# A change to a kernel

A Trainium2 kernel in raw Bass. Each change is traced through the code before it is run; then its result is given, and at the end why.

## The inputs

From the reference program:

~~~python
D_MODEL = 1024
BATCH = 1
SEQ = 256
DEPTH = 1
N_HEADS = 8
HEAD_DIM = 64
ATTN_WIDTH = N_HEADS * HEAD_DIM
CONV_WIDTH = D_MODEL // 2
CONV_KERNEL = 31
MOBA_BLOCK = 256
MOBA_TOPK = 3
Q_CHUNK = 64
D_FF = 4 * D_MODEL
EPS = 1e-6
IN_COLS = 3 * ATTN_WIDTH + 2 * CONV_WIDTH + 2 * D_MODEL
kernel_name = "hybrid_moba_conformer_conv_block"
_drawn_inputs = setup_inputs
def setup_inputs(seed: int = 0) -> dict:
    key = jax.random.key(seed)
    ks = jax.random.split(key, 20)
    n = jax.random.normal
    f = jnp.float32
    return {
        "x": n(ks[0], (BATCH, SEQ, D_MODEL), f),
        "g_mix": 1.0 + 0.02 * n(ks[1], (DEPTH, D_MODEL), f),
        "w_in": n(ks[2], (DEPTH, D_MODEL, IN_COLS), f) * D_MODEL ** -0.5,
        "b_glu": 0.02 * n(ks[3], (DEPTH, 2 * CONV_WIDTH), f),
        "w_dw": n(ks[4], (DEPTH, CONV_KERNEL, CONV_WIDTH), f) * CONV_KERNEL ** -0.5,
        "b_dw": 0.02 * n(ks[5], (DEPTH, CONV_WIDTH), f),
        "ln_g": 1.0 + 0.02 * n(ks[6], (DEPTH, CONV_WIDTH), f),
        "ln_b": 0.02 * n(ks[7], (DEPTH, CONV_WIDTH), f),
        "w_conv_pw": n(ks[8], (DEPTH, CONV_WIDTH, D_MODEL), f) * CONV_WIDTH ** -0.5,
        "b_conv_pw": 0.02 * n(ks[9], (DEPTH, D_MODEL), f),
        "w_attn_up": n(ks[10], (DEPTH, ATTN_WIDTH, D_MODEL), f) * ATTN_WIDTH ** -0.5,
        "w_out": n(ks[11], (DEPTH, D_MODEL, D_MODEL), f) * D_MODEL ** -0.5,
        "g_ffn": 1.0 + 0.02 * n(ks[12], (DEPTH, D_MODEL), f),
        "w_ff1": n(ks[13], (DEPTH, D_MODEL, D_FF), f) * D_MODEL ** -0.5,
        "w_ff2": n(ks[14], (DEPTH, D_FF, D_MODEL), f) * D_FF ** -0.5,
        "g_final": 1.0 + 0.02 * n(ks[15], (D_MODEL,), f),
    }
def setup_inputs(seed=0):
    import zlib
    import numpy as np
    out = dict(_drawn_inputs(seed))
    spreads = {}
    factors = {'g_mix': 6.01,
     'b_glu': 8.0,
     'b_dw': 12.966,
     'ln_g': 26.14,
     'ln_b': 26.5,
     'b_conv_pw': 18.977,
     'g_ffn': 8.832,
     'g_final': 8.102}
    for name, (base, spread) in spreads.items():
        noise = np.random.default_rng([zlib.crc32(name.encode()), seed]).standard_normal(out[name].shape)
        drawn = base * np.exp(spread * noise) if base else spread * noise
        out[name] = __import__('jax').numpy.asarray(drawn.astype(out[name].dtype))
    for name, factor in factors.items():
        out[name] = (out[name] * factor).astype(out[name].dtype)
    return out
~~~

## The kernel

This version passes the check below. Parts that the changes do not touch are left out, as marked.

~~~python
from contextlib import ExitStack
import concourse.bass as bass
from concourse import mybir
P = 128
T = 256
TT = T // P
D = 1024
KD = D // P
HEADS, HD = 8, 64
A = HEADS * HD
C = D // 2
CC = C // P
TAPS = 31
F = 4 * D
W = 512
HK = 4
# ... lines 17 to 21 left out
AHEAD = 3
AHEAD_LOOP = 2
OUT_AT = (512, 608)
SCALED = ((0, 0, 512), (1, 0, 288), (1, 288, 608))
ORDER = [3, 4, 0, 1, 2, 5, 6, 7, 8]
UG, Q, K, V, GA, GC = 1, 2, 3, 4, 5, 7
U_ATTN = 2 * len(ORDER)
U_CONV = U_ATTN + 2
U_OUT = U_CONV + 2
U_FF = U_OUT + 4
FB = F // W
U_LOOP = U_FF + 2
U_LAST = U_LOOP + 4 * (FB - 1)
UNITS = U_LAST + 2
assert U_LOOP % SLOTS == 0
S_VEC = 1
GLU_AT = {2: 0, 4: 1}
Q_BANKS = (0, 1, 4, 5)
# ... lines 40 to 53 stand in the diff
CONV += [(tap, c) for tap in range(1, 10) for c in (2, 3)]
# ... lines 55 to 61 stand in the diff
BF16 = mybir.dt.bfloat16
ALU = mybir.AluOpType
ACT = mybir.ActivationFunctionType
AX = mybir.AxisListType
V_BGLU, V_BDW, V_LNG, V_LNB, V_GFFN = 0, 8, 12, 16, 20
VROWS = 28
DW_ROWS = 112
# ... lines 69 to 74 stand in the diff
def build(nc, x, g_mix, w_in, b_glu, w_dw, b_dw, ln_g, ln_b, w_conv_pw, b_conv_pw,
          w_attn_up, w_out, g_ffn, w_ff1, w_ff2, g_final, out):
# ... lines 77 to 84 left out
    def unit_source(n):
        if n < U_ATTN:
            b, half = divmod(n, 2)
            rows = win_v[:, HK * half:HK * half + HK]
# ... lines 89 to 98 left out
        b, half = divmod(n, 2)
        col = (ORDER[0] + part) * W + b * W // 2
        return win_v[:, HK * half:HK * half + HK, col:col + W // 2]
    with ExitStack() as ctx:
        def sb(name, shape, dt=F32):
            return ctx.enter_context(nc.sbuf_tensor(name, shape, dt))
        def sem(name):
            return ctx.enter_context(nc.semaphore(name))
# ... lines 107 to 110 left out
        a_hi, a_lo = a_both[:, :, 0], a_both[:, :, 1]
        b_both = sb("b_both", [P, KD, 2, T], F32R)
        b_hi, b_lo = b_both[:, :, 0], b_both[:, :, 1]
        res = sb("res", [P, TT, D])
        nat = sb("nat", [P, TT, D])
        gates = sb("gates", [P, 2, TT, D])
# ... lines 117 to 124 stand in the diff
        conv = sb("conv", [P, CC, T])
        silu_x = sb("silu_x", [P, CC, T])
# ... lines 127 to 131 left out
        mask = sb("mask", [P, TT, P])
        zero_b = sb("zero_b", [P, W], BF16)
        first_sig = sb("first_sig", [P, 1])
# ... lines 135 to 138 left out
        rstd = sb("rstd", [P, 3 + TT, TT])
# ... lines 140 to 142 left out
        q_scale = sb("q_scale", [P, TT])
        q_neg = sb("q_neg", [P, 4])
        smax = sb("smax", [P, PAIRS, 4])
        nbias = sb("nbias", [P, PAIRS, 4])
        psums = sb("psums", [P, PAIRS, 4])
        rinv = sb("rinv", [P, PAIRS, 4])
        root = sb("root", [P, 1])
        gmix_rows = o_t[0:KD, 2, 0:P]
        vec_rows = o_t[0:VROWS, 0, 0:P]
# ... lines 152 to 159 stand in the diff
        TB, SB0 = 4, 6
        def x_chunk(k):
            bank = (4, 5, 2, 2, 3, 3, 7, 7)[k]
# ... lines 163 to 183 stand in the diff
        x_full = [sem(f"x_full{t}") for t in range(TT)]
        first_parts = [sem(f"first_parts{part}") for part in range(2)]
# ... lines 186 to 198 left out
        gmix_tr = sem("gmix_tr")
# ... lines 200 to 205 stand in the diff
        hi_made = sem("hi_made")
        lo_made = sem("lo_made")
        used = sem("used")
# ... lines 209 to 219 left out
        evac = sem("evac")
# ... lines 221 to 228 left out
        tap_added = sem("tap_added")
# ... lines 230 to 242 left out
        q_made = sem("q_made")
# ... lines 244 to 248 left out
        k_made = sem("k_made")
# ... lines 250 to 255 stand in the diff
        p_tr = sem("p_tr")
        pt_made = sem("pt_made")
        pv_done = sem("pv_done")
        rinv_made = sem("rinv_made")
        norm_made = sem("norm_made")
        ot_made = sem("ot_made")
        o_hi = sem("o_hi")
# ... lines 263 to 368 left out
        def _(act):
            act.dma_start(gmix_rows, g_mix.rearrange("l (c p) -> (l c) p", p=P)).then_inc(gmix_full, 16)
            for row, v in ((V_BGLU, b_glu), (V_BDW, b_dw), (V_LNG, ln_g), (V_LNB, ln_b), (V_GFFN, g_ffn)):
                rows = v.shape[1] // P
                act.dma_start(o_t[row:row + rows, 0, 0:P], v.rearrange("l (c p) -> (l c) p", p=P)).then_inc(vec_full, 16)
            def high(n):
                act.wait_ge(raw_full[n % SLOTS], raw_count(n))
                if n >= SLOTS:
                    act.wait_ge(used, n - SLOTS + 1)
                part = slice(0, HK) if n > 3 else slice(2, HK)
                nc.scalar.copy(w_hi[:, n % SLOTS, part], raw[:, n % SLOTS, part]).then_inc(hi_made, 1)
# ... lines 380 to 386 left out
            for pair in range(4):
# ... lines 388 to 395 left out
                if pair == 2:
                    act.wait_ge(second_full, 32)
                    nc.scalar.copy(w_hi[:, 1, 0:2], raw[:, 1, 0:2]).then_inc(second_hi, 1)
            high(1)
            act.wait_ge(third_full, 32)
            nc.scalar.copy(w_hi[:, 2, 0:2], raw[:, 2, 0:2]).then_inc(third_hi, 1)
# ... lines 402 to 407 left out
            nc.scalar.copy(w_hi[:, 3, 0:2], raw[:, 3, 0:2]).then_inc(fourth_hi, 1)
            def queries_out():
                act.wait_ge(used, 2 * Q + 2)
# ... lines 411 to 470 stand in the diff
                    i = tap - TAPS_DVE
                    for c in range(CC):
                        w = tap * CC + c
                        dst = tap_out(i - 1)[:, c] if i else conv_part[:, c]
                        nc.scalar.activation(dst, z[:, c, tap:tap + T], ACT.Copy,
                                             scale=dw[:, w:w + 1]).then_inc(tap_made if i else part_first, 1)
            def set_bias(col):
                act.wait_ge(bias_full, 16)
                for t in range(TT):
                    act.wait_ge(m_attn, 2 * col + t + 1)
                    nc.scalar.copy(ps[:, 2 * (1 - col) + t], bias_bc[:, col * W:col * W + W]).then_inc(bias_set, 1)
            for n in range(U_LOOP):
# ... lines 483 to 495 stand in the diff
                    for c in (2 * GLU_AT[n], 2 * GLU_AT[n] + 1):
                        act.wait_ge(glu_tr, c + 1)
                        nc.scalar.activation(conv[:, c], ps[:, TB + c, T:2 * T], ACT.Sigmoid,
                                             bias=vec[:, V_BGLU + CC + c:V_BGLU + CC + c + 1]).then_inc(glu_sig, 1)
# ... lines 500 to 502 left out
                    for c in (2 * GLU_AT[n], 2 * GLU_AT[n] + 1):
                        act.wait_ge(z_made, c + 1)
                        nc.scalar.activation(conv[:, c], z[:, c, 0:T], ACT.Identity, scale=dw[:, c:c + 1],
                                             bias=vec[:, V_BDW + c:V_BDW + c + 1]).then_inc(conv_first, 1)
# ... lines 507 to 509 left out
                if n == S_ROW:
                    act.wait_ge(row_tr, 1)
                    nc.scalar.copy(rstd_row[:], ps[:, SB0, 0:T]).then_inc(row_made, 1)
                if n == 2 * K + 1:
# ... lines 514 to 542 stand in the diff
                        act.wait_ge(zc_made, c // 2 + 1)
                        nc.scalar.activation(o_t[:, c], conv[:, c], ACT.Sigmoid, bias=vec[:, V_LNB + c:V_LNB + c + 1],
                                             scale=vec[:, V_LNG + c:V_LNG + c + 1]).then_inc(silu_sig, 1)
                    for half in range(2):
                        act.wait_ge(silu_made, half + 1)
                        pair = slice(2 * half, 2 * half + 2)
                        nc.scalar.copy(b_hi[:, CC + 2 * half:CC + 2 * half + 2], silu_x[:, pair]).then_inc(cz_hi, 1)
                if n in (U_CONV + 1, U_OUT):
                    col, bank = n - U_CONV - 1, (TB, SB0)[n - U_CONV - 1]
                    for t in range(TT):
                        act.wait_ge(m_tr, 2 * col + t + 1)
                        nc.scalar.copy(a_hi[:, 4 * col:4 * col + 4, t * P:t * P + P], tile_chunks(bank, t)).then_inc(m_hi, 1)
                if n in (U_OUT + 3, U_FF):
                    half = 0 if n == U_OUT + 3 else 1
                    act.wait_ge(h_tr, half + 1)
                    for c in range(4):
                        k = 4 * half + c
                        nc.scalar.activation(b_hi[:, k], chunks(2 - 2 * half)[:, c], ACT.Copy,
                                             scale=vec[:, V_GFFN + k:V_GFFN + k + 1]).then_inc(h_hi, 1)
# ... lines 562 to 579 left out
            for t in range(TT):
                for col in range(2):
                    nc.scalar.activation(ps[:, 2 * t + col], res[:, t, col * W:col * W + W], ACT.Copy,
                                         scale=ms[:, 1, t:t + 1]).then_inc(sums_set, 1)
# ... lines 584 to 610 left out
            def scaled_out(t, at):
                act.wait_ge(rstd_made, 3 + t)
                act.wait_ge(y_scaled, 2 + 3 * t)
                nc.scalar.activation(res[:, t, at:D], gates[:, 0, t, at:D], ACT.Copy,
                                     scale=rstd[:, 3 + t, 0:1]).then_inc(out_made_act, 1)
# ... lines 616 to 627 left out
        def _(dve):
            def low(n):
                dve.wait_ge(hi_made, n + 1)
                nc.vector.tensor_tensor(w_lo[:, n % SLOTS], raw[:, n % SLOTS], w_hi[:, n % SLOTS].bitcast(F32),
                                        ALU.subtract).then_inc(lo_made, 1)
# ... lines 633 to 667 left out
            nc.vector.tensor_scalar(ms[:, 0], sq_sum[:, 0, 0:TT], 1.0 / D, EPS, ALU.mult, ALU.add).then_inc(ms_made, 1)
# ... lines 669 to 672 left out
            def conv_products(step, part=slice(None)):
                for m in conv_share(step)[part]:
                    tap, c = CONV[m]
                    if tap == 1:
                        dve.wait_ge(conv_first, c + 1)
                    else:
                        dve.wait_ge(conv_step, conv_before(m) + 1)
# ... lines 680 to 699 stand in the diff
                    dve.wait_ge(q_cross, half + 1)
                    part = qk_t[:, 0, 2 * half:2 * half + 2]
                    nc.vector.tensor_tensor(part, ps[:, bank:bank + 2, 0:T], part, ALU.add).then_inc(q_made, 1)
            def keys_sum():
                dve.wait_ge(row_made, 1)
                row = rstd_row[:].rearrange("p (c t) -> p c t", c=1).to_broadcast([P, 2, T])
                for half in range(2):
                    bank = K_BANKS[2 * half]
                    dve.wait_ge(k_cross, half + 1)
                    part = qk_t[:, 1, 2 * half:2 * half + 2]
                    nc.vector.tensor_tensor(part, ps[:, bank:bank + 2, 0:T], part, ALU.add).then_inc(k_sum, 1)
# ... lines 711 to 714 left out
            def inverse(p):
                dve.wait_ge(exp_made, p + 1)
                nc.vector.reciprocal(rinv[:, p], psums[:, p]).then_inc(rinv_made, 1)
# ... lines 718 to 722 left out
            for n in range(U_LOOP):
                if n in GLU_AT:
                    dve.wait_ge(vec_made, 2)
                    for c in (2 * GLU_AT[n], 2 * GLU_AT[n] + 1):
                        dve.wait_ge(glu_sig, c + 1)
                        nc.vector.scalar_tensor_tensor(out=z[:, c, PAD:PAD + T], in0=ps[:, TB + c, 0:T],
                                                       scalar=vec[:, V_BGLU + c:V_BGLU + c + 1], in1=conv[:, c],
                                                       op0=ALU.add, op1=ALU.mult).then_inc(z_made, 1)
                    dve.wait_ge(z_made, 2 * GLU_AT[n] + 2)
                    dve.wait_ge(const_made, 4)
                if n == S_QSCALE:
                    dve.wait_ge(rstd_made, 1)
                    nc.vector.tensor_scalar(q_scale[:], rstd[:, 0, 0:TT], SCALE, None, ALU.mult).then_inc(q_scaled, 1)
# ... lines 736 to 745 stand in the diff
                    nc.vector.tensor_tensor(conv[:], conv[:], conv_part, ALU.add).then_inc(conv_made, 1)
                if n == S_LN:
                    dve.wait_ge(conv_tr, 1)
                    for t in range(TT):
                        nc.vector.bn_stats(stats[:, t], ps[:, TB + t]).then_inc(ln_chain, 1)
# ... lines 751 to 755 left out
                    nc.vector.tensor_scalar(ln_var[:], mean_var[:, :, 1], EPS, None, ALU.add).then_inc(ms_made, 1)
                if n == S_SILU:
# ... lines 758 to 763 left out
                    for half in range(2):
                        dve.wait_ge(zc_made, half + 1)
                        for c in (2 * half, 2 * half + 1):
                            nc.vector.tensor_scalar(silu_x[:, c], conv[:, c], vec[:, V_LNG + c:V_LNG + c + 1],
                                                    vec[:, V_LNB + c:V_LNB + c + 1], ALU.mult, ALU.add).then_inc(silu_lin, 1)
                    for half in range(2):
# ... lines 770 to 772 left out
                        nc.vector.tensor_tensor(silu_x[:, pair], silu_x[:, pair], o_t[:, pair], ALU.mult).then_inc(silu_made, 1)
                    for half in range(2):
                        pair = slice(2 * half, 2 * half + 2)
                        dve.wait_ge(cz_hi, half + 1)
                        nc.vector.tensor_tensor(b_lo[:, CC + 2 * half:CC + 2 * half + 2], silu_x[:, pair],
                                                b_hi[:, CC + 2 * half:CC + 2 * half + 2].bitcast(F32),
                                                ALU.subtract).then_inc(cz_lo, 1)
# ... lines 780 to 786 stand in the diff
                                                gates[:, 0, t, col * W:col * W + W], ALU.mult).then_inc(m_attn, 1)
                if n in (U_CONV + 1, U_OUT):
                    col, bank = n - U_CONV - 1, (TB, SB0)[n - U_CONV - 1]
# ... lines 790 to 814 left out
                if n in (U_OUT + 2, U_OUT + 3):
                    col = n - U_OUT - 2
                    for t in range(TT):
                        tile_products(n, t)
                        part = res[:, t, col * W:col * W + W]
                        nc.vector.tensor_tensor(part, ps[:, 2 * (1 - col) + t], part, ALU.add).then_inc(res2, 1)
                if n == U_FF:
                    dve.wait_ge(sq_made, 2 * TT)
                    nc.vector.tensor_scalar(ms[:, 1], sq_sum[:, 1, 0:TT], 1.0 / D, EPS, ALU.mult, ALU.add).then_inc(ms_made, 1)
                    dve.wait_ge(ms_made, 3)
                    nc.vector.reciprocal(rsq[:], ms[:, 1]).then_inc(rsq_made, 1)
                if n == S_QSUM:
# ... lines 827 to 843 stand in the diff
                                            ALU.subtract).then_inc(o_lo, 1)
            def hidden_sum(crosses):
                for half in range(2):
                    pair = slice(2 * half, 2 * half + 2)
                    dve.wait_ge(cross_made, crosses + (half + 1))
                    nc.vector.tensor_tensor(hid[:, pair], ps[:, TB + 2 * half:TB + 2 * half + 2, 0:T], hid[:, pair],
                                            ALU.add).then_inc(sum_made, 1)
            def hidden_square(blocks):
                dve.wait_ge(sum_made, blocks * 2)
                nc.vector.scalar_tensor_tensor(out=hid_sq, in0=hid, scalar=0.0, in1=hid, op0=ALU.max,
                                               op1=ALU.mult).then_inc(square_made, 1)
# ... lines 855 to 906 left out
            nc.vector.reciprocal(rstd[:, 4, 0:1], root[:]).then_inc(rstd_made, 1)
            final_scale(1)
        @block.tensor
        def _(pe):
            def transpose(dst, src):
                return nc.tensor.transpose(dst, src, ident[0:src.shape[0], 0:src.shape[0]])
            def products(slot, k, hi, lo, bank, t, start, stop, seeded=False):
                dst = ps[:, bank]
                tok = slice(t * P, t * P + P)
                nc.tensor.matmul(dst, lo[:, tok], w_hi[:, slot, k], start=start, stop=False, skip_group_check=seeded)
                nc.tensor.matmul(dst, hi[:, tok], w_hi[:, slot, k], start=False, stop=False, skip_group_check=seeded)
                return nc.tensor.matmul(dst, hi[:, tok], w_lo[:, slot, k], start=False, stop=stop, skip_group_check=seeded)
# ... lines 919 to 933 stand in the diff
            pe.wait_ge(zero_made, 1)
            for _ in range(WARM):
                nc.tensor.matmul(ps[:, 0], zero_b[:, 0:P], zero_b[:], start=True, stop=True)
            pe.wait_ge(ident_made, 1)
            pe.wait_ge(gmix_full, 16)
            transpose(ps[:, SB0, 0:KD], gmix_rows).then_inc(gmix_tr, 1)
# ... lines 940 to 989 left out
            for k in (2, 3):
# ... lines 991 to 1026 stand in the diff
                    for part in range(2):
                        for t in range(TT):
                            col = hb * W + part * (W // 2) + c % 2 * P
                            last = transpose(ps[:, TB + c, part * T + t * P:part * T + t * P + P], nat[:, t, col:col + P])
                    last.then_inc(glu_tr, 1)
            def turned(n, banks):
                weights(n)
                for c in range(CC):
                    if n == 2 * Q and c == 2:
                        pe.wait_ge(z_made, 2)
                    if n == 2 * K and c == 2:
                        pe.wait_ge(z_made, CC)
# ... lines 1039 to 1043 left out
                    for k in range(HK):
                        kk = HK * (n % 2) + k
                        last = nc.tensor.matmul(ps[:, banks[c], 0:T], w_lo[:, n % SLOTS, k, cols], a_hi[:, kk],
                                                start=False, stop=kk == KD - 1)
                    if n == 2 * Q and c == 1:
                        glu_transposed(GLU_AT[n])
# ... lines 1050 to 1056 stand in the diff
                last.then_inc(conv_tr, 1)
# ... lines 1058 to 1072 stand in the diff
                    pe.wait_ge(fourth_lo, 1)
# ... lines 1074 to 1082 stand in the diff
                if n == S_ROW:
                    pe.wait_ge(rstd_made, 1)
                    pe.wait_ge(vec_made, 1)
# ... lines 1086 to 1102 stand in the diff
                for t in range(TT):
                    transpose(ps[:, SB0, t * P:t * P + P], mean_var[:, t, 0:1].to_broadcast([P, P]))
                for t in range(TT):
                    last = transpose(ps[:, SB0, T + t * P:T + t * P + P], rstd[:, 1, t:t + 1].to_broadcast([P, P]))
                last.then_inc(moments_tr, 1)
            def merged_transposed(col, bank):
                for t in range(TT):
                    pe.wait_ge(merged, 2 * col + t + 1)
                    for c in range(4):
                        last = transpose(tile_chunks(bank, t)[:, c], nat[:, t, col * W + c * P:col * W + c * P + P])
                    last.then_inc(m_tr, 1)
            def res_transposed(col):
# ... lines 1115 to 1118 left out
                                                res[:, t, col * W + c * P:col * W + c * P + P], ident[:], is_transpose=True,
                                                start=c % 2 == 0 and t == 0, stop=c % 2 == 1 and t == 1)
# ... lines 1121 to 1134 stand in the diff
                        pe.wait_ge(m_lo, 2)
                        pe.wait_ge(merged, 2 * col + 2)
                    else:
                        pe.wait_ge(m_lo, 4)
# ... lines 1139 to 1145 stand in the diff
                        cols = slice(c * P, c * P + P)
                        if sums is not None and c % 2 == 0:
# ... lines 1148 to 1221 left out
~~~

## The check

Each version is built for the chip and then run in the instruction-level simulator with its race detector on. The run must end, and the outputs must be finite and agree with the reference within bounds. A version can fail by a data race, a semaphore race, a deadlock, NaN or inf, wrong values, a read of memory that it has not written, or a refusal by the build. The simulator fills memory that was never written with NaN and refuses most reads of bytes that still belong to an earlier tile.

## Change 1, to the kernel above

~~~diff
--- before.py
+++ after.py
@@ -40,14 +40,13 @@
 S_QSCALE, S_QSUM, S_KSUM = 6, 6, 8
 K_BANKS = (2, 3, 6, 7)
 S_ROW = 3
-S_SCORES = {9: (0, 1), 12: (2, 3)}
-S_VALUES = (12, 15)
-S_O_OUT = 14
+S_SCORES, S_PROBS, S_VALUES = 9, 13, 14
 CONV_BETWEEN = 3
 PAIRS = HEADS // 2
 S_OLO = 15
-S_GATE = 16
 S_PART = 15
+TAKEN = (0, 1, V, GA, 6, 7, 8)
+BLOCK_BANK = {0: 0, 1: 2, V: 0, GA: 0, 6: 0, 7: 0, 8: 6}
 S_LN = 16
 S_SILU = U_ATTN
 CONV = [(tap, c) for tap in range(1, 10) for c in (0, 1)]
@@ -55,7 +54,7 @@
 TAPS_ACT = {5: (26,), 6: (27, 28), 7: (29, 30)}
 TAPS_DVE = TAPS - sum(len(taps) for taps in TAPS_ACT.values())
 CONV += [(tap, c) for tap in range(10, TAPS_DVE) for c in range(4)]
-CONV_AT = {2: 6, 3: 12, 4: 9, 5: 9, 6: 6, 7: 5, 8: 2, 9: 6, 10: 8, 11: 12, 12: 11, 13: 9, 14: 5}
+CONV_AT = {2: 6, 3: 12, 4: 9, 5: 9, 6: 6, 7: 5, 8: 2, 9: 8, 10: 8, 11: 8, 12: 8, 13: 8, 14: 11}
 assert len(CONV) == sum(CONV_AT.values()) == (TAPS_DVE - 1) * 4
 F32 = mybir.dt.float32
 F32R = mybir.dt.float32r
@@ -69,6 +68,8 @@
 def conv_share(step):
     first = sum(CONV_AT[m] for m in CONV_AT if m < step)
     return range(first, first + CONV_AT.get(step, 0))
+def evacuated(b, t):
+    return TT * TAKEN.index(b) + t + 1
 def conv_before(m):
     tap, c = CONV[m]
     return CONV.index((tap - 1, c)) if tap > 1 else None
@@ -117,8 +118,7 @@
         v_nat = sb("v_nat", [P, TT, A])
         rstd_row = sb("rstd_row", [P, T])
         qk_t = sb("qk_t", [P, 2, CC, T])
-        probs = sb("probs", [P, 768])
-        probs_t = sb("probs_t", [P, 768])
+        probs_t = sb("probs_t", [P, 2 * 768])
         o_t = sb("o_t", [P, CC, T])
         PAD = TAPS - 1
         z = sb("z", [P, CC, PAD + T])
@@ -152,8 +152,8 @@
         dw_rows = o_t[0:TAPS * CC, 1, 0:P]
         bias_bc = gfin_bc
         conv_part = silu_x[:]
-        probs_of = (probs[:], nat[:, 0, 0:768])
-        probs_t_of = (probs_t[:], nat[:, 1, 0:768])
+        probs_of = (nat[:, 0, 0:768], nat[:, 1, 0:768], gates[:, 1, 0, 0:768], gates[:, 1, 1, 0:768])
+        probs_t_of = (probs_t[:], qk_t[:].rearrange("p a c t -> p (a c t)")[:, 0:2 * 768])
         hid = nat[:, 0, :].rearrange("p (c t) -> p c t", c=4)
         hid_sq = nat[:, 1, :].rearrange("p (c t) -> p c t", c=4)
         ps = ctx.enter_context(nc.psum_tensor("ps", [P, 8, W], F32))
@@ -163,21 +163,20 @@
             return ps[:, bank, k % 2 * T:k % 2 * T + T]
         def tile_chunks(bank, t):
             return ps[:, bank + t, :].rearrange("p (c t) -> p c t", c=4)
-        def pair_banks(p):
-            return (TB, SB0)[p % 2]
+        def late_rows(p):
+            bank = 2 + p // 2 * 2
+            return ps[:, bank:bank + 2, 256 * (p % 2):256 * (p % 2) + 256]
+        def early_rows(p, pairs=1):
+            return ps[:, 6:8, P * p:P * p + P * pairs]
         def o_pair(p):
-            if p < 2:
-                return ps[:, 2, p * T:p * T + T]
-            return ps[:, pair_banks(p) + 1, T:2 * T]
+            return ps[:, 2 + p // 2, p % 2 * T:p % 2 * T + T]
         def o_group(group):
-            if group == 0:
-                return ps[:, 2].rearrange("p (c t) -> p c t", c=2)
-            return ps[:, TB + 1:SB0 + 2:2, T:2 * T]
+            return ps[:, 2 + group].rearrange("p (c t) -> p c t", c=2)
         def moment_row(m):
             row = ps[:, SB0, m * T:m * T + T].rearrange("p (c t) -> p c t", c=1)
             return row.to_broadcast([P, 2, T])
         def tap_out(i):
-            return gates[:, i // 2, i % 2].rearrange("p (c t) -> p c t", c=CC)
+            return gates[:, 1 - i // 2, i % 2].rearrange("p (c t) -> p c t", c=CC)
         def chunks(bank):
             return ps[:, bank:bank + 2, :].rearrange("p b n -> p (b n)").rearrange("p (c t) -> p c t", c=4)
         raw_full = [sem(f"raw_full{i}") for i in range(SLOTS)]
@@ -200,6 +199,7 @@
         gmix_made = sem("gmix_made")
         zero_made = sem("zero_made")
         tile_done = sem("tile_done")
+        block_tile = sem("block_tile")
         vec_full = sem("vec_full")
         dw_full = sem("dw_full")
         bc_full = sem("bc_full")
@@ -250,6 +250,8 @@
         mask_made = sem("mask_made")
         scored = sem("scored")
         masked = sem("masked")
+        first_masked = sem("first_masked")
+        first_max = sem("first_max")
         max_made = sem("max_made")
         nbias_made = sem("nbias_made")
         exp_made = sem("exp_made")
@@ -411,60 +413,60 @@
                 for half in range(2):
                     bank = Q_BANKS[2 * half]
                     nc.scalar.copy(qk_t[:, 0, 2 * half:2 * half + 2], ps[:, bank:bank + 2, T:2 * T]).then_inc(q_cross, 1)
-            def take(b):
-                bank = 2 * (b % 2)
-                act.wait_ge(used, 2 * b + 2)
+            def take(b, t):
+                if t == 0 and b >= V:
+                    act.wait_ge(block_tile, b - V + 1)
+                else:
+                    act.wait_ge(used, 2 * b + 2)
                 if b == 0:
                     act.wait_ge(rstd_made, 1)
                 if b == GA:
                     act.wait_ge(tap_added, 16 * (TAPS - TAPS_DVE - 1))
                 if b == GA:
-                    dst, fn = gates[:, 0, :, 0:W], ACT.Copy
+                    dst, fn = gates[:, 0, t, 0:W], ACT.Copy
                 elif b < 2:
-                    dst, fn = nat[:, :, b * W:b * W + W], ACT.Copy
+                    dst, fn = nat[:, t, b * W:b * W + W], ACT.Copy
                 elif b == V:
-                    dst, fn = v_nat[:], ACT.Copy
+                    dst, fn = v_nat[:, t], ACT.Copy
                 else:
                     g, col = divmod(b - GA, 2)
-                    dst, fn = gates[:, g, :, col * W:col * W + W], ACT.Sigmoid
-                for t in range(TT):
-                    last = nc.scalar.activation(dst[:, t], ps[:, bank + t], fn, scale=rstd[:, 0, t:t + 1])
-                last.then_inc(evac, 1)
+                    dst, fn = gates[:, g, t, col * W:col * W + W], ACT.Sigmoid
+                nc.scalar.activation(dst, ps[:, BLOCK_BANK[b] + t], fn, scale=rstd[:, 0, t:t + 1]).then_inc(evac, 1)
             def keys_out():
                 act.wait_ge(used, 2 * K + 2)
                 for half in range(2):
                     bank = K_BANKS[2 * half]
                     nc.scalar.copy(qk_t[:, 1, 2 * half:2 * half + 2], ps[:, bank:bank + 2, T:2 * T]).then_inc(k_cross, 1)
             def exps(p):
-                act.wait_ge(nbias_made, p + 1)
-                bank, rows = pair_banks(p), probs_of[p % 2]
+                act.wait_ge(nbias_made, p // 2 * 2 + 2)
+                if p == 2:
+                    act.wait_ge(tap_added, 16 * 2)
+                rows = probs_of[p]
                 for h in range(2):
-                    nc.scalar.activation(rows[:, 256 * h:256 * h + 256], ps[:, bank + h, 0:256], ACT.Exp,
+                    nc.scalar.activation(rows[:, 256 * h:256 * h + 256], late_rows(p)[:, h], ACT.Exp,
                                          bias=nbias[:, p, h:h + 1], scale=q_scale[:, 1:2], accum_out=psums[:, p, h:h + 1])
                 for h in range(2):
-                    last = nc.scalar.activation(rows[:, 512 + 128 * h:640 + 128 * h], ps[:, bank + h, 256:384],
-                                                ACT.Exp, bias=nbias[:, p, 2 + h:3 + h], scale=q_scale[:, 0:1],
+                    last = nc.scalar.activation(rows[:, 512 + 128 * h:640 + 128 * h], early_rows(p)[:, h], ACT.Exp,
+                                                bias=nbias[:, p, 2 + h:3 + h], scale=q_scale[:, 0:1],
                                                 accum_out=psums[:, p, 2 + h:3 + h])
                 last.then_inc(exp_made, 1)
             def normalise(p):
                 act.wait_ge(rinv_made, p + 1)
                 act.wait_ge(exp_made, p + 1)
                 for h in range(2):
-                    part = probs_of[p % 2][:, 256 * h:256 * h + 256]
+                    part = probs_of[p][:, 256 * h:256 * h + 256]
                     nc.scalar.activation(part, part, ACT.Copy, scale=rinv[:, p, h:h + 1])
                 for h in range(2):
-                    part = probs_of[p % 2][:, 512 + 128 * h:640 + 128 * h]
+                    part = probs_of[p][:, 512 + 128 * h:640 + 128 * h]
                     last = nc.scalar.activation(part, part, ACT.Copy, scale=rinv[:, p, 2 + h:3 + h])
                 last.then_inc(norm_made, 1)
             def o_out(group):
                 act.wait_ge(pv_done, group + 1)
                 nc.scalar.copy(o_t[:, 2 * group:2 * group + 2], o_group(group)).then_inc(ot_made, 1)
-            def probs_out(p):
-                act.wait_ge(p_tr, p + 1)
-                if p > 1:
-                    act.wait_ge(pv_done, 1)
-                bank = pair_banks(p)
-                nc.scalar.copy(probs_t_of[p % 2], ps[:, bank:bank + 2, :].rearrange("p b n -> p (b n)")[:, 0:768]).then_inc(pt_made, 1)
+            def probs_out(group):
+                act.wait_ge(p_tr, group + 1)
+                nc.scalar.copy(probs_t_of[group],
+                               ps[:, 2 + 3 * group:5 + 3 * group, :].rearrange("p b n -> p (b n)")).then_inc(pt_made, 1)
             def tap_products(step):
                 for tap in TAPS_ACT.get(step, ()):
                     act.wait_ge(z_made, CC)
@@ -483,13 +485,14 @@
                 if n == U_ATTN + 1:
                     set_bias(0)
                 if n == S_VEC:
-                    take(0)
+                    take(0, 0)
+                    take(0, 1)
                     act.wait_ge(vec_tr, 1)
                     nc.scalar.copy(vec[:], ps[:, SB0, P:P + VROWS]).then_inc(vec_made, 1)
                     act.wait_ge(dw_tr, 1)
                     nc.scalar.copy(dw[:], ps[:, SB0 + 1, P:P + TAPS * CC]).then_inc(vec_made, 1)
                     high(AHEAD)
-                if n and n + AHEAD < U_LOOP + AHEAD_LOOP and n not in GLU_AT and n not in S_VALUES and n - 1 not in S_SCORES:
+                if n and n + AHEAD < U_LOOP + AHEAD_LOOP and n not in GLU_AT and n not in (S_SCORES + 1, S_SCORES + 2, S_SCORES + 3, S_PROBS, S_OLO):
                     high(n + AHEAD)
                 if n in GLU_AT:
                     act.wait_ge(vec_made, 1)
@@ -514,29 +517,42 @@
                     keys_out()
                 elif n == 2 * Q + 1:
                     queries_out()
-                elif n < U_ATTN and n % 2 == 1 and 0 < n // 2 <= GA:
-                    take(n // 2)
-                if n in S_VALUES:
-                    group = S_VALUES.index(n)
-                    probs_out(2 * group)
-                    probs_out(2 * group + 1)
+                elif n == 3:
+                    take(1, 0)
+                    take(1, 1)
+                if n == S_SCORES:
+                    take(V, 0)
+                    take(V, 1)
+                    high(n + AHEAD + 1)
+                    nc.scalar.activation(first_sig[:], zero_b[:, 0:1], ACT.Exp)
+                    for p in range(PAIRS - 1):
+                        exps(p)
+                if n == 2 * GA + 1:
+                    take(GA, 0)
+                    exps(PAIRS - 1)
+                    take(GA, 1)
                     high(n + AHEAD)
-                    o_out(group)
-                if n in S_SCORES:
-                    high(n + AHEAD + 1)
-                    for p in S_SCORES[n]:
-                        exps(p)
-                    for p in S_SCORES[n]:
+                    for p in range(PAIRS):
                         normalise(p)
-                if n < U_ATTN and n % 2 == 1 and n // 2 > GA:
-                    take(n // 2)
-                if n == S_GATE:
-                    act.wait_ge(evac, GA - 1)
+                if n == S_PROBS:
+                    take(GA + 1, 0)
+                    take(GA + 1, 1)
+                    probs_out(0)
+                    probs_out(1)
+                    high(n + AHEAD - 1)
+                    high(n + AHEAD)
+                if n == S_OLO:
+                    o_out(0)
+                    o_out(1)
+                    act.wait_ge(ot_made, 2)
+                    nc.scalar.copy(b_hi[:, 0:CC], o_t[:]).then_inc(o_hi, 1)
+                    high(n + AHEAD)
+                    act.wait_ge(evac, evacuated(GA, 1))
                     part = gates[:, 0, :, 0:W]
                     nc.scalar.activation(part, part, ACT.Sigmoid).then_inc(gate_made, 1)
-                if n == S_OLO:
-                    act.wait_ge(ot_made, 2)
-                    nc.scalar.copy(b_hi[:, 0:CC], o_t[:]).then_inc(o_hi, 1)
+                if n in (2 * GC + 1, 2 * GC + 3):
+                    take(n // 2, 0)
+                    take(n // 2, 1)
                 if n == S_SILU:
                     act.wait_ge(o_lo, 1)
                     for c in range(CC):
@@ -680,20 +696,29 @@
                     w = tap * CC + c
                     nc.vector.scalar_tensor_tensor(out=conv[:, c], in0=z[:, c, tap:tap + T], scalar=dw[:, w:w + 1],
                                                    in1=conv[:, c], op0=ALU.mult, op1=ALU.add).then_inc(conv_step, 1)
-            def row_max(p):
-                dve.wait_ge(scored, p + 1)
+            def late_max(group):
                 dve.wait_ge(mask_made, 1)
-                bank = pair_banks(p)
-                diagonals = ps[:, bank:bank + 2, P:3 * P]
-                nc.vector.tensor_tensor(diagonals, diagonals, mask[:].rearrange("p (h s) k -> p h (s k)", h=1).to_broadcast([P, 2, 2 * P]),
-                                        ALU.add).then_inc(masked, 1)
-                dve.wait_ge(masked, p + 1)
-                nc.vector.tensor_reduce(smax[:, p, 0:2], ps[:, bank:bank + 2, 0:256], AX.X,
-                                        ALU.max).then_inc(max_made, 1)
-                nc.vector.tensor_reduce(smax[:, p, 2:4], ps[:, bank:bank + 2, 256:384], AX.X,
-                                        ALU.max).then_inc(max_made, 1)
-                dve.wait_ge(max_made, 2 * p + 2)
-                nc.vector.tensor_tensor(nbias[:, p], smax[:, p], q_neg[:], ALU.mult).then_inc(nbias_made, 1)
+                dve.wait_ge(scored, 2 * group + 2)
+                for p in (2 * group, 2 * group + 1):
+                    late = late_rows(p)
+                    nc.vector.tensor_tensor(late[:, :, P:2 * P], late[:, :, P:2 * P], mask[:], ALU.add).then_inc(masked, 1)
+                for p in (2 * group, 2 * group + 1):
+                    dve.wait_ge(masked, p + 1)
+                    nc.vector.tensor_reduce(smax[:, p, 0:2], late_rows(p), AX.X, ALU.max).then_inc(max_made, 1)
+            def early_max():
+                dve.wait_ge(scored, PAIRS)
+                for group in range(2):
+                    rows = early_rows(2 * group, 2)
+                    both = mask[:].rearrange("p (h s) k -> p h (s k)", h=1).to_broadcast([P, 2, 2 * P])
+                    nc.vector.tensor_tensor(rows, rows, both, ALU.add).then_inc(first_masked, 1)
+                dve.wait_ge(first_masked, 2)
+                for p in range(PAIRS):
+                    nc.vector.tensor_reduce(smax[:, p, 2:4], early_rows(p), AX.X, ALU.max).then_inc(first_max, 1)
+            def exponent_bias(group):
+                dve.wait_ge(first_max, PAIRS)
+                for p in (2 * group, 2 * group + 1):
+                    dve.wait_ge(max_made, p + 1)
+                    nc.vector.tensor_tensor(nbias[:, p], smax[:, p], q_neg[:], ALU.mult).then_inc(nbias_made, 1)
             def queries_sum():
                 for half in range(2):
                     bank = Q_BANKS[2 * half]
@@ -736,10 +761,13 @@
                     for at, t in ((0, 1), (2, 0)):
                         nc.vector.tensor_scalar(q_neg[:, at:at + 2], rstd[:, 0, t:t + 1].to_broadcast([P, 2]), -SCALE, None,
                                                 ALU.mult).then_inc(q_scaled, 1)
-                if n in S_SCORES:
+                if n == S_SCORES:
                     dve.wait_ge(q_scaled, 3)
-                    for p in S_SCORES[n]:
-                        row_max(p)
+                    late_max(0)
+                    early_max()
+                    exponent_bias(0)
+                    late_max(1)
+                    exponent_bias(1)
                 if n == S_PART:
                     dve.wait_ge(tap_added, 16 * (TAPS - TAPS_DVE - 1))
                     dve.wait_ge(conv_step, (TAPS_DVE - 1) * CC)
@@ -780,7 +808,7 @@
                 if n in (U_ATTN, U_ATTN + 1):
                     col = n - U_ATTN
                     dve.wait_ge(used, n + 1)
-                    dve.wait_ge(evac, len(ORDER) - 2)
+                    dve.wait_ge(evac, evacuated(8, 1))
                     dve.wait_ge(gate_made, 1)
                     for t in range(TT):
                         nc.vector.tensor_tensor(nat[:, t, col * W:col * W + W], ps[:, 2 * (1 - col) + t],
@@ -827,17 +855,16 @@
                     queries_sum()
                 if n == S_KSUM:
                     keys_sum()
-                if n == S_OLO:
-                    conv_products(n)
-                if n and n + AHEAD < U_LOOP + AHEAD_LOOP:
+                if n == S_LN:
+                    low(n + AHEAD - 1)
+                if n and n + AHEAD < U_LOOP + AHEAD_LOOP and n != S_LN - 1:
                     low(n + AHEAD)
-                if n in S_SCORES:
-                    first, second = S_SCORES[n]
-                    inverse(first)
+                if n == S_SCORES:
+                    for p in range(PAIRS - 1):
+                        inverse(p)
                     conv_products(n, slice(0, CONV_BETWEEN))
-                    inverse(second)
-                if n != S_OLO:
-                    conv_products(n, slice(CONV_BETWEEN if n in S_SCORES else 0, None))
+                    inverse(PAIRS - 1)
+                conv_products(n, slice(CONV_BETWEEN if n == S_SCORES else 0, None))
                 if n == S_OLO:
                     dve.wait_ge(o_hi, 1)
                     nc.vector.tensor_tensor(b_lo[:, 0:CC], o_t[:], b_hi[:, 0:CC].bitcast(F32),
@@ -919,15 +946,17 @@
             def weights(n):
                 pe.wait_ge(hi_made, n + 1)
                 pe.wait_ge(lo_made, n + 1)
-            def unit(n, hi, lo, first, bank, start, stop, between=None, place=HK - 1, tiles=False,
-                     seeded=False):
+            def unit(n, hi, lo, first, bank, start, stop, between=None, place=HK - 1, tiles=None,
+                     seeded=False, free=None):
                 weights(n)
                 for t in range(TT):
+                    if free is not None:
+                        pe.wait_ge(evac, free[t])
                     for k in range(HK):
                         last = products(n % SLOTS, k, hi[:, first + k], lo[:, first + k], bank(t), t,
                                         start and k == 0, stop and k == HK - 1, seeded)
-                        if tiles and t == 0 and k == HK - 1:
-                            last.then_inc(tile_done, 1)
+                        if tiles is not None and t == 0 and k == HK - 1:
+                            last.then_inc(tiles, 1)
                         if t == 0 and k == place and between is not None:
                             between()
                 last.then_inc(used, 1)
@@ -991,36 +1020,33 @@
                 last = low_products(1, k)
             last.then_inc(used, 1)
             def scores(p):
-                if p > 1:
-                    pe.wait_ge(pt_made, p - 1)
-                for s, at, keys in ((1, 0, 256), (0, 256, 128)):
+                for s, keys in ((1, 256), (0, 128)):
                     for h in range(2):
                         rows = slice(HD * h, HD * h + HD)
-                        last = nc.tensor.matmul(ps[:, pair_banks(p) + h, at:at + keys], qk_t[rows, 0, p, s * P:s * P + P],
+                        dst = (late_rows(p) if s else early_rows(p))[:, h]
+                        last = nc.tensor.matmul(dst, qk_t[rows, 0, p, s * P:s * P + P],
                                                 qk_t[rows, 1, p, 0:keys], start=True, stop=True)
                 last.then_inc(scored, 1)
             def probs_transposed(p):
+                pe.wait_ge(exp_made, PAIRS)
                 pe.wait_ge(norm_made, p + 1)
                 for h in range(2):
                     for blk, at in enumerate((512 + P * h, 256 * h, 256 * h + P)):
-                        o = (3 * h + blk) * P
-                        last = transpose(ps[:, pair_banks(p) + o // W, o % W:o % W + P], probs_of[p % 2][:, at:at + P])
-                last.then_inc(p_tr, 1)
+                        o = 768 * p + (3 * h + blk) * P
+                        last = transpose(ps[:, 2 + o // W, o % W:o % W + P], probs_of[p][:, at:at + P])
+                return last
             def values(p):
-                pe.wait_ge(pt_made, p + 1)
+                pe.wait_ge(pt_made, p // 2 + 1)
                 for kb in range(2):
                     for h in range(2):
                         head = slice(HD * (2 * p + h), HD * (2 * p + h) + HD)
-                        at = 3 * h * P + 2 * P * kb
+                        at = 768 * (p % 2) + 3 * h * P + 2 * P * kb
                         last = nc.tensor.matmul(o_pair(p)[HD * h:HD * h + HD, kb * P:T], v_nat[:, kb, head],
-                                                probs_t_of[p % 2][:, at:at + T - kb * P], start=kb == 0, stop=kb == 1)
+                                                probs_t_of[p // 2][:, at:at + T - kb * P], start=kb == 0, stop=kb == 1)
                 return last
-            def pairs_transposed(group):
-                probs_transposed(2 * group)
-                probs_transposed(2 * group + 1)
             def glu_transposed(hb):
                 pe.wait_ge(vec_made, 2)
-                pe.wait_ge(evac, hb + 1)
+                pe.wait_ge(evac, evacuated(hb, 1))
                 if hb == 1:
                     pe.wait_ge(row_made, 1)
                 for c in (2 * hb, 2 * hb + 1):
@@ -1050,7 +1076,6 @@
                 last.then_inc(used, 1)
             def conv_transposed():
                 pe.wait_ge(conv_made, 1)
-                pe.wait_ge(ot_made, 2)
                 for t in range(TT):
                     for c in range(CC):
                         last = transpose(ps[:, TB + t, c * P:c * P + P], conv[:, c, t * P:t * P + P])
@@ -1058,15 +1083,11 @@
             for n in range(1, U_ATTN):
                 b, half = divmod(n, 2)
                 if half == 0 and b in (Q, K):
-                    pe.wait_ge(evac, b - 1)
+                    pe.wait_ge(evac, evacuated(b - Q, 1))
                 if n == 2 * GA:
                     pe.wait_ge(k_made, 2)
-                if half == 0 and b > GA:
-                    pe.wait_ge(evac, b - 3)
                 if n == 2 * V:
                     pe.wait_ge(q_made, 2)
-                if n == S_O_OUT:
-                    pe.wait_ge(ot_made, 1)
                 if n == 2:
                     pe.wait_ge(third_lo, 1)
                 if n == 3:
@@ -1074,9 +1095,9 @@
                 if b in (Q, K):
                     turned(n, Q_BANKS if b == Q else K_BANKS)
                 elif n > 1:
-                    unit(n, a_hi, a_lo, HK * half, lambda t: 2 * (b % 2) + t, half == 0, half == 1,
-                         (lambda: glu_transposed(GLU_AT[n])) if n in GLU_AT else
-                         (lambda: pairs_transposed(S_VALUES.index(n))) if n in S_VALUES else conv_transposed if n == S_LN else None)
+                    unit(n, a_hi, a_lo, HK * half, lambda t: BLOCK_BANK[b] + t, half == 0, half == 1,
+                         (lambda: glu_transposed(GLU_AT[n])) if n in GLU_AT else conv_transposed if n == S_LN else None, tiles=block_tile if b >= V and half == 1 else None,
+                         free=[evacuated(b - 1, t) for t in range(TT)] if half == 0 and GA <= b <= GC else None)
                 if n == S_VEC:
                     pe.wait_ge(dw_full, 16 * 2)
                     transpose(ps[:, SB0 + 1, P:P + TAPS * CC], dw_rows).then_inc(dw_tr, 1)
@@ -1086,17 +1107,20 @@
                     for t in range(TT):
                         last = transpose(ps[:, SB0, t * P:t * P + P], rstd[:, 0, t:t + 1].to_broadcast([P, P]))
                     last.then_inc(row_tr, 1)
-                if n == S_VALUES[0]:
-                    pe.wait_ge(evac, GA - 1)
-                if n in S_VALUES:
-                    group = S_VALUES.index(n)
-                    values(2 * group)
-                    values(2 * group + 1).then_inc(pv_done, 1)
-                if n in S_SCORES:
+                if n == S_SCORES:
                     pe.wait_ge(k_made, 2)
                     pe.wait_ge(q_made, 2)
-                    for p in S_SCORES[n]:
+                    for p in range(PAIRS):
                         scores(p)
+                if n == S_PROBS:
+                    for group in range(2):
+                        probs_transposed(2 * group)
+                        probs_transposed(2 * group + 1).then_inc(p_tr, 1)
+                if n == S_VALUES:
+                    pe.wait_ge(evac, evacuated(V, 1))
+                    for group in range(2):
+                        values(2 * group)
+                        values(2 * group + 1).then_inc(pv_done, 1)
             def moments_transposed():
                 pe.wait_ge(stats_made, 1)
                 pe.wait_ge(rstd_made, 2)
@@ -1121,14 +1145,14 @@
                 last.then_inc(h_tr, 1)
             for col in range(2):
                 pe.wait_ge(o_lo, 1)
-                pe.wait_ge(evac, len(ORDER) - 3 + col)
+                pe.wait_ge(evac, evacuated(8, 0) if col == 0 else evacuated(GC, 1))
                 unit(U_ATTN + col, b_hi, b_lo, 0, lambda t: 2 * (1 - col) + t, True, True,
                      moments_transposed if U_ATTN + col == S_SILU else None, place=1)
             for col in range(2):
                 pe.wait_ge(bias_set, 2 * col + 2)
                 pe.wait_ge(cz_lo, 2)
                 unit(U_CONV + col, b_hi, b_lo, CC, lambda t: 2 * (1 - col) + t, False, True,
-                     (lambda: merged_transposed(0, TB)) if col == 1 else None, tiles=True, seeded=True)
+                     (lambda: merged_transposed(0, TB)) if col == 1 else None, tiles=tile_done, seeded=True)
             for half in range(2):
                 for col in range(2):
                     if half == 0:
@@ -1139,7 +1163,7 @@
                     unit(U_OUT + 2 * half + col, a_hi, a_lo, HK * half, lambda t: 2 * (1 - col) + t, half == 0, half == 1,
                          ((lambda: merged_transposed(1, SB0)) if half == 0 and col == 0 else
                           (lambda: res_transposed(0)) if half == 1 and col == 1 else None),
-                         place=1 if half == 1 else HK - 1, tiles=True)
+                         place=1 if half == 1 else HK - 1, tiles=tile_done)
             def up(slot, j, between=None, place=1, sums=None, groups=(range(4),)):
                 for group in groups:
                     for c in group:
~~~

### Trace

1. Hunks in order.
- Constants: `S_SCORES, S_PROBS, S_VALUES = 9, 13, 14`; `TAKEN`, `BLOCK_BANK` (V, 5, 6, 7 in banks 0-1, block 8 in 6-7); `CONV_AT` still sums to 100; `evacuated`.
- Buffers: `probs` removed, `probs_t` doubled; `probs_of` in `nat` and `gates[:, 1]`; `probs_t_of[1]` in `qk_t`.
- PSUM views `late_rows`, `early_rows`, `o_pair`, `o_group`; `tap_out` flips its gate index.
- New semaphores `block_tile`, `first_masked`, `first_max`.
- ScalarE: per-tile `take`, `exps`, `normalise`, `probs_out`, new schedule.
- VectorE: `late_max`, `early_max`, `exponent_bias`, moved `low`, `inverse`.
- TensorE: `unit` gains `free`; `scores`, `probs_transposed`, `values` rewritten; waits on `ot_made` and `evac` removed.

2. `evac` counts. ScalarE takes run in the order 0, 1, V (n=9), GA (n=11), 6 (n=13), 7 (n=15), 8 (n=17), two increments each, matching `TAKEN`: V gives 5, 6; GA 7, 8; block 6 gives 9, 10; block 7 gives 11, 12; block 8 gives 13, 14. `block_tile` is raised at units 9, 11, 13, 15, 17 as 1..5, and `b - V + 1` matches. At t=0, k=3 `last` is tile 0's final matmul; the `used` increment sits on tile 1's, so no instruction carries two.

3. `high` coverage. The general line skips 10, 11, 12, 13, 15. It gives high(12) at n=9; the block at n=9 gives 13, n=11 gives 14, n=13 gives 15 and 16, the general line at n=14 gives 17, n=15 gives 18, n=16 gives 19. The order is unbroken. `low`: n=14 gives 17, n=15 none, n=16 gives 18 and 19. `SLOTS` is not printed. `U_LOOP` = 28.

4. Banks 0-1 reuse. Unit 10 waits `evac` 5, 6; unit 12 waits 7, 8; unit 14 waits 9, 10. Each wait precedes that tile's first matmul, which closes the overwrite. U_ATTN col 1 writes banks 0-1 after `evacuated(GC, 1)` = 12.

5. Scores at n=9. Pairs 0, 1 write banks 2-3 (columns 0:256, 256:512), pairs 2, 3 banks 4-5, and all early rows write banks 6-7 at columns 128p. `k_made` 2 and `q_made` 2 follow the reads of the K and Q banks. Does VectorE touch banks 2-3 while TensorE writes there? `late_max(0)` waits `scored` 2; pairs 2, 3 then write only banks 4-7. `early_max` waits `scored` 4. Each matmul is a single start/stop group, so clearing bits costs no data. The h=0 and h=1 row tiles go to different banks.

6. VectorE against ScalarE in PSUM. `exps(0)` waits `nbias_made` 2. `exponent_bias(0)` waited `first_max` 4 and `max_made` 1, 2, so all VectorE accesses of banks 2-3 and 6-7 are finished. `late_max(1)` then works in banks 4-5, which ScalarE reads only after `nbias_made` 4. `max_made` counts 1..4 by pair. `mask` is [P, 2, 128], the shape of `late[:, :, P:2 * P]`. The broadcast `both` requires both planes to be the same causal mask, and the new use requires the same; the lines that fill it are left out.

7. Destinations of `exps`. `nat[:, 0]` and `nat[:, 1]` were last read by `glu_transposed` on TensorE, ordered through `glu_tr`, which ScalarE waited on. `gates[:, 1, 0/1]` are now `tap_out(0)`, `tap_out(1)`. Taps 26..30 give i = 0..4; i=1..4 write `tap_out(0..3)`: `gates[:, 1, 0]`, `[1, 1]`, `[0, 0]`, `[0, 1]`. An accumulating DMA, counted by `tap_added` in 16s up to 64, reads them. `exps(2)` waits `tap_added >= 32` before writing `gates[:, 1, 0]`, and `exps(3)` follows `take(GA, 0)`, which waits 64.

8. Can the value 32 be met by the wrong increments? The Trainium skill, DMA: Bandwidth & Descriptors, states that with two DMAs in flight on one semaphore a later one's early completions can fill the count, and that accumulating DMAs onto the same bytes must wait for the earlier one's semaphore. All four add into `conv_part`, so a correct passing kernel has to chain them, each issued after the earlier one's full count; with that chain 32 is exact. The issuing lines are left out. If they name buffers through `tap_out`, the flip follows them. Nothing printed shows a fault here.

9. Deadlock around n=9..13. ScalarE `exps(0..2)` need scores and VectorE, and `exps(2)` also `tap_added` 32. `inverse(3)` on VectorE blocks on `exps(3)`, which follows `take(GA, 0)`, needing `block_tile` 2 from unit 11. Unit 11 needs `lo_made` 12, low(11), issued at n=8. `take(GA, 1)` needs `used` 12, the same unit. VectorE's low(12) at n=9 needs high(12), which sits before `take(V, 0)` and needs at most `used` 9 for four slots, or 11 for two. In this order high(12) precedes the exps while unit 10 needs `evac` 5, 6, which come after it; with `AHEAD = 3` the slot count exceeds three, and 28 % SLOTS == 0 gives 4 or more. Unit 13 needs low(13), issued at n=10 after `inverse(3)`. No cycle forms.

10. n=13. Transposes fill columns 768p onward from bank 2: group 0 banks 2-4, group 1 banks 5-7. They wait `exp_made` 4, so every score read is done. `probs_out(0)` reads banks 2-4 while TensorE writes 5-7. `probs_out(1)` overwrites `qk_t` after `p_tr` 2, a TensorE increment later than all score matmuls. high(15), high(16) need `used` 12, 13. Unit 14 needs only weights 14.

11. n=14. `values(0)`, `values(1)` write bank 2 after `pt_made` 1; `values(2)`, `values(3)` write bank 3. `o_out(0)` reads bank 2 while group 1 writes bank 3. The h halves use different quadrants, and each pair's group closes before the next start. kb=0 covers offsets 0..256 (early, late keys 0), kb=1 offset 256: the transposed order agrees.

12. `take(7, ·)` writes `gates[:, 1, t, 0:512]`, read by the transposes. ScalarE waited `p_tr` 2 in `probs_out(1)` beforehand. Unit 16 writes banks 6-7 and `conv_transposed` banks 4-5; `values(2)` earlier waited `pt_made` 2, which covers both copies, so the dropped `ot_made` wait is replaced. U_ATTN col 0 writes banks 2-3 after `o_lo`, behind `o_hi` and `ot_made` 2.

13. `moments_transposed` writes bank 6 during unit 18, after `evacuated(8, 0)` = 13; `take(8, 1)` reads bank 7 only. The readers of `moment_row` touch bank 6 alone. `merged_transposed(1, SB0)` reaches bank 7 after `merged`, behind VectorE's wait for `evac` 14.

14. The dummy `Exp` into `first_sig` reads `zero_b`, ordered transitively through TensorE's `zero_made` wait and `block_tile`. Any earlier ScalarE write of `first_sig` is followed by many completed waits downstream. The in-place Sigmoid on `gates[:, 0]` waits `evac` 8. VectorE at n=15 needs `o_hi`, which ScalarE raises before high(18), while unit 15 needs low(15) from n=12, waiting on high(15) after `probs_out`; TensorE's transposes need only unit 13. That closes too. SBUF use is unchanged: 768 columns removed, 768 added.

15. No printed line yields a fault. The riskiest new access is `exps(2)` overwriting `gates[:, 1, 0]`, closed by `act.wait_ge(tap_added, 16 * 2)` provided the unprinted DMAs are chained; a semaphore race there is the leading alternative. The forecast is a pass.

Verdict before the run: it passes the check (chance of passing: 70 in 100).

### Result

The version passed the check.

## Why change 1 passed

A near version failed with a data race:

~~~text
PsumBankConflict: PSUM bank conflict (core 0): PE WRITE(ps) and the earlier PE WRITE(ps) both use PSUM bank 2, partitions 0-31, and nothing orders them: the earlier instruction is PE instruction #317 and engine PE is only synchronized with PE instructions through #268. PSUM collision: two Tensor Engine matmuls from different row tiles (stationary operands at SBUF partitions 0 and 64, tiling mode 64x128) write the same PSUM bank quadrant (partitions 0-127 and 0-127) without ordering. The PE array runs different row tiles of one tiling mode concurrently; on trn2 this is NRT error 1004 (PSUM_COLLISION) at 4 or more fp32 columns per matmul and silently wrong sums at 1-2 columns.
[cut]
~~~

From that version to this one (the hunks that bear on the fault; 7 others are left out):

~~~diff
--- before.py
+++ after.py
@@ -42,6 +42,4 @@
 S_ROW = 3
 S_SCORES, S_PROBS, S_VALUES = 9, 13, 14
-ROW_BANKS = (2, 3, 5, 6)
-FIRST_BANKS = (4, 7)
 CONV_BETWEEN = 3
 PAIRS = HEADS // 2
@@ -166,9 +164,9 @@
         def tile_chunks(bank, t):
             return ps[:, bank + t, :].rearrange("p (c t) -> p c t", c=4)
-        def late_rows(p, h):
-            return ps[:, ROW_BANKS[p], 256 * h:256 * h + 256]
-        def early_rows(p, h):
-            at = 256 * (p % 2) + P * h
-            return ps[:, FIRST_BANKS[p // 2], at:at + P]
+        def late_rows(p):
+            bank = 2 + p // 2 * 2
+            return ps[:, bank:bank + 2, 256 * (p % 2):256 * (p % 2) + 256]
+        def early_rows(p, pairs=1):
+            return ps[:, 6:8, P * p:P * p + P * pairs]
         def o_pair(p):
             return ps[:, 2 + p // 2, p % 2 * T:p % 2 * T + T]
@@ -757,6 +764,9 @@
                 if n == S_SCORES:
                     dve.wait_ge(q_scaled, 3)
-                    for p in range(PAIRS):
-                        row_max(p)
+                    late_max(0)
+                    early_max()
+                    exponent_bias(0)
+                    late_max(1)
+                    exponent_bias(1)
                 if n == S_PART:
                     dve.wait_ge(tap_added, 16 * (TAPS - TAPS_DVE - 1))
~~~

The tightest place is the score matmuls in `scores(p)`. `rows = slice(HD * h, HD * h + HD)` starts the stationary operand at SBUF partition 0 for h=0 and 64 for h=1, so the two heads are different row tiles. The Trainium skill, PSUM — Partial Sum Buffer, states that different row tiles may not use one bank at the same time, and the message gives the same rule. No wait stands between the two matmuls.

The near version's `late_rows(p, h)` returned `ps[:, ROW_BANKS[p], 256 * h:256 * h + 256]`. For p=0 both heads wrote bank 2, at columns 0:256 and 256:512, on partitions 0-127. That fits the message: bank 2, operands at partitions 0 and 64. The message does not map PE instruction #317 to a line; it is likely the h=0 late matmul of pair 0. Its `early_rows(p, h)` had the same layout in banks 4 and 7 (not run to that point).

The passing views make h the bank index: `ps[:, bank:bank + 2, ...]` and `ps[:, 6:8, ...]`, taken as `[:, h]`. Banks 2, 4, 6 receive only h=0 scores and banks 3, 5, 7 only h=1. The kernel before the change did the same through `pair_banks(p) + h`. Because two pairs now share banks 2-3 and two share banks 4-5, `exps` waits for `nbias_made, p // 2 * 2 + 2`, the count of both pairs; banks 6-7, which all pairs share, are covered by the wait for `first_max` in `exponent_bias`.

The trace in hindsight. Step 5 decided it: "The h=0 and h=1 row tiles go to different banks", the property the near version lacked. Step 6 closed the VectorE and ScalarE overlap in banks 2-3 and 6-7.

Step 10 is false in "Unit 14 needs only weights 14": through `free` it also waits for `evac` 9 and 10, as step 4 says; ScalarE raises both before `probs_out(0)`, so no cycle forms. Step 14 is false in "TensorE's transposes need only unit 13": they also wait for `exp_made` and `norm_made`, which ScalarE raises by n=11, before high(15). Step 13 stands.

Steps 6 (mask planes), 8 (chained `tap_added` DMAs), 9 (`SLOTS`) and 14 (earlier `first_sig` write) rested on left-out lines. The pass settles these for the simulator: no semaphore race on `tap_added` at 32, no deadlock, correct values. It shows nothing about the chip.

To carry over. When score matmuls of one tiling mode whose stationary operands start at different SBUF partitions (0 and 64) are repacked in PSUM, check that no two of them from different row tiles write the same bank quadrant without ordering, such as a wait for the earlier matmul's completion or an explicit drain. Disjoint columns of one bank do not separate them.
